# A change to a kernel

A Trainium2 kernel in raw Bass. Each change is traced through the code before it is run; then its result is given, and at the end why.

## The inputs

From the reference program:

~~~python
D_MODEL = 1024
BATCH = 1
SEQ = 256
DEPTH = 2
N_MIXERS = 4
PLE_DIM = 256
ALPHA = (2 * DEPTH) ** 0.25
BETA_INIT = (8 * DEPTH) ** -0.25
LN_EPS = 1e-5
GM_CHUNK = 128
GM_WIDTH = 2 * D_MODEL
GM_GROUPS = 8
FOX_HEADS = 16
FOX_HEAD_DIM = D_MODEL // FOX_HEADS
FOX_BLOCK = 128
GDN_HEADS = 8
GDN_DK = 128
GDN_DV = 128
GDN_CONV = 4
GDN_CHUNK = 64
SSD_INNER = 2 * D_MODEL
SSD_HEAD_DIM = 64
SSD_HEADS = SSD_INNER // SSD_HEAD_DIM
SSD_GROUPS = 4
SSD_STATE = 128
SSD_CONV = 4
SSD_CHUNK = 64
D_FF = 3584
N_EXPERTS = 8
TOP_K = 2
N_LAYERS_PER_MIXER = tuple((DEPTH - m + N_MIXERS - 1) // N_MIXERS for m in range(N_MIXERS))
N_DENSE = (DEPTH + 1) // 2
N_MOE = DEPTH // 2
kernel_name = "hybrid_interleaved_gmlp_fox_gdn_ssd_moe"
~~~

The reference program's inputs, by name, type and shape:

~~~text
x: float32 [1, 256, 1024]
p: float32 [2, 1, 256, 256]
ln_g: float32 [2, 2, 1024]
ln_b: float32 [2, 2, 1024]
gm_w_in: float32 [1, 1024, 4096]
gm_b_in: float32 [1, 4096]
gm_ln_g: float32 [1, 2048]
gm_ln_b: float32 [1, 2048]
gm_w_s: float32 [1, 8, 128, 128]
gm_b_s: float32 [1, 8, 128]
gm_w_out: float32 [1, 2048, 1024]
fox_w_in: float32 [1, 1024, 3088]
fox_b_f: float32 [1, 16]
fox_w_out: float32 [1, 1024, 1024]
gdn_w_in: float32 [0, 1024, 4112]
gdn_conv_w: float32 [0, 4, 3072]
gdn_a_log: float32 [0, 8]
gdn_dt_bias: float32 [0, 8]
gdn_norm_g: float32 [0, 128]
gdn_w_out: float32 [0, 1024, 1024]
ssd_w_in: float32 [0, 1024, 5152]
ssd_conv_w: float32 [0, 4, 3072]
ssd_conv_b: float32 [0, 3072]
ssd_dt_bias: float32 [0, 32]
ssd_a_log: float32 [0, 32]
ssd_d: float32 [0, 32]
ssd_norm_g: float32 [0, 2048]
ssd_w_out: float32 [0, 2048, 1024]
ffn_w_gate: float32 [1, 1024, 3584]
ffn_w_up: float32 [1, 1024, 3584]
ffn_w_down: float32 [1, 3584, 1024]
moe_w_router: float32 [1, 1024, 8]
moe_w_gate: float32 [1, 8, 1024, 3584]
moe_w_up: float32 [1, 8, 1024, 3584]
moe_w_down: float32 [1, 8, 3584, 1024]
ple_w_gate: float32 [2, 1024, 1024]
ple_b_gate: float32 [2, 1024]
ple_w_proj: float32 [2, 256, 1024]
~~~

## The kernel

This version passes the check below. Parts that the changes do not touch are left out, as marked.

~~~python
from contextlib import ExitStack
import concourse.bass as bass
from concourse import mybir
F32 = mybir.dt.float32
F32R = mybir.dt.float32r
BF16 = mybir.dt.bfloat16
I32 = mybir.dt.int32
ALU = mybir.AluOpType
ACT = mybir.ActivationFunctionType
AX = mybir.AxisListType.X
P = 128
W = 512
# ... lines 13 to 15 left out
CAP = 96
G3 = 32
LN_EPS = 1e-5
def build_trunk(nc, x, p, ln_g, ln_b, gm_w_in, gm_b_in, gm_ln_g, gm_ln_b, gm_w_s, gm_b_s, gm_w_out,
                fox_w_in, fox_b_f, fox_w_out, ffn_w_gate, ffn_w_up, ffn_w_down,
                moe_w_router, moe_w_gate, moe_w_up, moe_w_down, ple_w_gate, ple_b_gate, ple_w_proj, out):
    _, S, D = x.shape
    DEPTH = p.shape[0]
    PD = p.shape[3]
    T = S // P
    KD = D // P
    GW = gm_w_out.shape[1]
    GG = gm_w_s.shape[1]
    GC = GW // GG
    H = fox_b_f.shape[1]
    DH = D // H
    FA = DH + 2
    F = ffn_w_down.shape[1]
    NE = moe_w_router.shape[2]
    NJ = F // W
    ALPHA = float((2 * DEPTH) ** 0.25)
    assert T == 2 and D == 2 * W and F % W == 0 and GW == 4 * W and GC * 2 == W and PD == 2 * P
    assert gm_w_s.shape[2] == P and S == 2 * P
# ... lines 39 to 46 left out
    G_FOUT = G_FIN + 2 * N_FIN
    G_PROJ = G_FOUT + D // (2 * P)
    G_MOE = G_PROJ + 1
    G_EXP = G_BLK * NJ
    CYC = NE * G_EXP // RING
    ROUNDS = -(-S // CAP)
# ... lines 53 to 59 stand in the diff
    GIN_ORDER = [*range(N_GIN // 2, N_GIN), *range(N_GIN // 2)]
    LINE = 512
    base = (nc.sbuf_base + LINE - 1) // LINE * LINE
    cursor = [base]
    def at(name, shape, dt, offset=None):
# ... lines 65 to 67 left out
        if offset is None:
# ... lines 69 to 80 left out
    xh, nxt = at("xh", [P, T, D], F32R, hth_at)
    xl, _ = at("xl", [P, T, D], F32R, nxt)
# ... lines 83 to 91 left out
    pp1, nxt = at("pp1", [P, T, D], F32, par_a)
# ... lines 93 to 103 left out
    iota_i = keep("iota_i", [P, P], I32)
    iota = keep("iota", [P, P])
# ... lines 106 to 113 left out
    wf = keep("wf", [P, KD, H])
    wfh = keep("wfh", [P, KD, H], F32R)
    wfl = keep("wfl", [P, KD, H], F32R)
    wr = keep("wr", [P, KD, NE])
    wrh = keep("wrh", [P, KD, NE], F32R)
    wrl = keep("wrl", [P, KD, NE], F32R)
# ... lines 120 to 127 left out
    small_t = keep("small_t", [P, S])
    def route(name, shape, dt=F32):
        t, iota_nxt[0] = at(name, shape, dt, iota_nxt[0])
        return t
    iota_nxt = [iota_at]
# ... lines 133 to 139 stand in the diff
    den = route("den", [P, T])
    member = route("member", [P, T, NE])
    assert iota_nxt[0] <= iota_at + 4 * P
    prio = keep("prio", [P, NE])
    prio_i = keep("prio_i", [P, NE], I32)
    w_top = keep("w_top", [P, 2, T])
    member_b = keep("member_b", [P, T, NE], BF16)
    slots = keep("slots", [P, T, ROUNDS * NE])
    comb = keep("comb", [P, T, NE])
    cnt = keep("cnt", [P, 1])
    cnt_i = keep("cnt_i", [P, 1], I32)
# ... lines 151 to 156 left out
    acc, nxt = at("acc", [P, T, D], F32, ph)
# ... lines 158 to 168 left out
    every, e_nxt = at("every", [P, T, NE, CAP], F32R, nxt)
# ... lines 170 to 187 left out
    ps = [nc.alloc_psum_tensor(f"ps{i}", [P, W], F32) for i in range(8)]
# ... lines 189 to 204 left out
    sum_read = sem("sum_read")
# ... lines 206 to 225 left out
    acc_init = sem("acc_init")
# ... lines 227 to 232 left out
    small_copied = sem("small_copied")
# ... lines 234 to 250 left out
    lg_full = sem("lg_full")
    gap_ready = sem("gap_ready")
    gap_exp = sem("gap_exp")
    mem_ready = sem("mem_ready")
    rank_full = sem("rank_full")
    route_ready = sem("route_ready")
    xh_ready = sem("xh_ready")
    xl_ready = sem("xl_ready")
# ... lines 259 to 262 left out
    gx_full = sem("gx_full")
# ... lines 264 to 277 left out
    proj_copied = sem("proj_copied")
    sc_full = sem("sc_full")
    sc_added = sem("sc_added")
    dve_step = sem("dve_step")
# ... lines 282 to 301 left out
    def _(sp):
        g = [0]
        def load(src, by_rows=False):
# ... lines 305 to 309 left out
            dst = flat(raw[:, slot]) if by_rows else raw[:, slot]
            sp.dma_start(dst, src).then_inc(raw_landed[slot], 16)
# ... lines 312 to 328 left out
        def block_loads(first, g0, gate, up, j, skip=0):
            for n in range(skip, 4):
                wait_load(g0 + n, first + n, cols((gate, up)[n // 2], j * W, n % 2))
        def wait_load(gv, gs, src, by_rows=False):
            slot = gs % RAW
            sp.wait_ge(streams[0]["lo"], gv - RAW + 1)
            dst = flat(raw[:, slot]) if by_rows else raw[:, slot]
            sp.dma_start(dst, src).then_inc(raw_landed[slot], 16)
        def swiglu_loads(first, g0, gate, up, down, headed=False):
            block_loads(first, g0, gate, up, 0, 2 if headed else 0)
            with sp.Fori(1, NJ) as j:
                gj = sp.snap(g0 + 4 + (j - 1) * G_BLK)
                block_loads(first + 4, gj, gate, up, j)
                for k in range(2):
                    wait_load(gj + 4 + k, first + 8 + k, rows(down, (j - 1) * W + k * 2 * P), True)
            for k in range(2):
                wait_load(g0 + G_EXP - 2 + k, first + G_EXP - 2 + k, rows(down, (NJ - 1) * W + k * 2 * P), True)
# ... lines 346 to 369 left out
        for n in range(N_RING):
# ... lines 371 to 374 left out
            elif n < RING:
                sp.wait_ge(gx_full, 2 * KD)
# ... lines 377 to 379 left out
        sp.wait_ge(route_ready, 1)
        with sp.If(sp.value_load(cnt_i[0:1, 0:1], min_val=0, max_val=S) > CAP):
            for r in range(1, ROUNDS):
                for n in range(N_RING):
                    if n == RING - 2:
                        sp.wait_ge(gx_full, (r + 1) * (2 * KD))
# ... lines 386 to 399 left out
    def _(pool):
        step = [0]
        def seq(ins):
            step[0] += 1
            ins.then_inc(const_step, 1)
            pool.wait_ge(const_step, step[0])
        def bcast(dst, src, s):
            pool.dma_start(dst, src.partition_broadcast(P)).then_inc(s, 16)
        seq(pool.memset(ident[:, :], 0.0))
        seq(pool.affine_select(out=ident[:, :], in_=ident[:, :], compare_op=ALU.not_equal, fill=1.0, base=0,
                               pattern=[[-1, P]], channel_multiplier=1))
        seq(pool.memset(ones[:, :], 1.0))
        seq(pool.affine_select(out=upper[:, :], in_=ones[:, :], compare_op=ALU.is_ge, fill=0.0, base=0,
                               pattern=[[1, P]], channel_multiplier=-1))
        seq(pool.memset(mask_f[:, :], 0.0))
        seq(pool.affine_select(out=mask_f[:, :], in_=mask_f[:, :], compare_op=ALU.is_ge, fill=-1e30, base=0,
                               pattern=[[-1, P]], channel_multiplier=1))
        seq(pool.tensor_copy(mask[:, :], mask_f[:, :]))
# ... lines 418 to 424 stand in the diff
        pool.wait_ge(streams[0]["hi"], 1)
        bcast(b_in[:, GW:GW + W], gm_b_in[0, GW:GW + W], b_in_landed[0])
        pool.wait_ge(streams[0]["hi"], 2)
# ... lines 428 to 442 left out
        pool.affine_select(out=ws_t[:, :, :], in_=ws_t[:, :, :], compare_op=ALU.is_ge, fill=0.0, base=0,
                           pattern=[[0, GG], [1, P]], channel_multiplier=-1).then_inc(ws_masked, 1)
        def norms(dst, layer, s):
            for n in range(2):
                bcast(dst[:, 2 * n, :], ln_g[layer, n], s)
                bcast(dst[:, 2 * n + 1, :], ln_b[layer, n], s)
# ... lines 449 to 452 left out
        def rest_lo(g, which=0):
# ... lines 454 to 458 left out
            pool.tensor_tensor(split[:, ss, 1], raw[:, slot], split[:, ss, 0].bitcast(F32), ALU.subtract).then_inc(st["lo"], 1)
        rest_lo(G_FFN + 1)
        pool.wait_ge(streams[0]["used"], G_FFN)
        pool.dma_start(pn0[:, :, :], p[0, 0].rearrange("(m p) n -> p m n", p=P)).then_inc(pn_landed[0], 16)
# ... lines 463 to 472 stand in the diff
    def _(act):
        s0 = streams[0]
        def round_hi(g, which=0):
# ... lines 476 to 485 left out
            nc.scalar.copy(split[:, ss, 0], raw[:, slot]).then_inc(st["hi"], 1)
        def round_at(gv, gs, rv):
            act.wait_ge(raw_landed[gs % RAW], rv * 16)
            act.wait_ge(s0["used"], gv - SPL + 1)
            nc.scalar.copy(split[:, gs % SPL, 0], raw[:, gs % RAW]).then_inc(s0["hi"], 1)
        nt = [0, 0]
        def tp_hi(dst, n=W, which=0):
            st = streams[which]
            act.wait_ge(st["tp"], nt[which] + 1)
            bank = ps[6 + nt[which] % 2]
            nc.scalar.copy(dst, bank[:, 0:n].rearrange("p (c t) -> p c t", t=P)).then_inc(st["tp_hi"], 1)
# ... lines 497 to 511 left out
        def chunk_hi_of(half, c):
            act.wait_ge(raw_landed[half] if c == 3 else chunk_landed[3 * half + c], 16)
            nc.scalar.copy(split[:, half, 0, c, :], raw[:, half, c, :]).then_inc(s0["hi"] if c == 3 else chunk_hi, 1)
# ... lines 515 to 524 left out
        for i in range(N_GIN):
# ... lines 526 to 529 left out
            dst = u[:, :, nb:nb + W] if nb < GW else v[:, :, nb - GW:nb - GW + W]
            nc.scalar.activation(dst, dst, ACT.Gelu_apprx_tanh).then_inc(gm_gelu, 1)
# ... lines 532 to 547 left out
        for m in range(T):
            nc.scalar.mul(acc[:, m, :], h[:, m, :], ALPHA).then_inc(acc_init, 1)
# ... lines 550 to 561 left out
        with act.Fori(1, NJ) as j:
            gj = act.snap(g + 4 + (j - 1) * G_BLK)
            rj = act.snap((g + 4) // RAW + j)
# ... lines 565 to 572 left out
            for m in range(T):
                act.wait_ge(s0["tp"], j * T + (n_tp - T + m + 1))
                nc.scalar.copy(bth[:, :, m * P:(m + 1) * P],
                               ps[6 + m][:, :].rearrange("p (c t) -> p c t", t=P)).then_inc(s0["tp_hi"], 1)
            for k in range(4, 7):
                rnd(k)
        nt[0] += (NJ - 1) * T
# ... lines 580 to 587 stand in the diff
        def ple(which, g0, ready, last):
            st = streams[which]
            for nb in range(2):
                for k in range(2):
# ... lines 592 to 603 left out
        tile_hi(0)
        round_hi(G_PLE + 1)
        norm_sqrt(2, 1)
        round_hi(G_PLE + 2)
# ... lines 608 to 616 stand in the diff
        nc.scalar.copy(wrh[:, :, :], wr[:, :, :]).then_inc(small_split, 1)
        for i in range(N_FIN):
            round_hi(G_FIN + 2 * i + 2)
            round_hi(G_FIN + 2 * i + 3)
            act.wait_ge(s0["used"], G_FIN + 2 * i + 2)
            what, half = i // 2, i % 2
            for m in range(T):
                bank = ps[(i + 1) % 2 * 2 + m]
                if what < 2:
                    dst = (q_nat, k_nat)[what][:, m, half * (H // 2):(half + 1) * (H // 2), 0:DH]
                    src = bank[:, :].rearrange("p (h d) -> p h d", d=DH)
                    ins = nc.scalar.mul(dst, src, DH ** -0.5) if what == 0 else nc.scalar.copy(dst, src)
                else:
                    ins = nc.scalar.copy(v_nat[:, m, half * W:(half + 1) * W], bank[:, :])
                ins.then_inc(fin_copied, 1)
            if i == 0:
                small_out(1, 5, H)
            if i == 1:
                act.wait_ge(f_abs, 1)
                nc.scalar.activation(a_f[:, :, :], a_f[:, :, :], ACT.Exp, scale=-1.0).then_inc(f_exp, 1)
# ... lines 637 to 639 left out
        for s in range(H + 1):
            if s < H:
                act.wait_ge(at_qk, s + 1)
                nc.scalar.copy(qk_t[0:FA, s % 2, :], ps[6 + s % 2][0:FA, :]).then_inc(at_qkc, 1)
            if s >= 1:
# ... lines 645 to 648 left out
                for m, (a, b) in enumerate(((0, P), (P, 3 * P))):
                    nc.scalar.activation(prob[:, hd % 2, a:b], ps[hd % 2][:, a:b], ACT.Exp,
# ... lines 651 to 653 left out
        for m in range(T):
            tp_hi(pth1[:, :, m * P:(m + 1) * P], 2 * P)
        round_hi(G_FOUT + 3)
        round_hi(G_PROJ)
# ... lines 658 to 673 stand in the diff
                    n = half * KD + k
                    act.wait_ge(gx_full, done * (2 * KD) + (n + 1))
                    nc.scalar.copy(xt[:, k, half * NQ:(half + 1) * NQ], ps[GX_BANK[n]][:, 0:NQ]).then_inc(gx_act, 1)
        def unfold(ready, hi, fold, done):
            act.wait_ge(s0["used"], ready)
            nc.scalar.copy(ysh[0:CAP, 0:W], ps[2][0:CAP, :]).then_inc(hi, 1)
            nc.scalar.copy(ysh[0:CAP, W:W + 2 * P], ps[3][0:CAP, 0:2 * P])
            for q in range(3):
                nc.scalar.copy(y_fold[q * G3:(q + 1) * G3, :], ps[2 + q // 2][CAP:P, q % 2 * 2 * P:(q % 2 + 1) * 2 * P])\
                    .then_inc(fold, 1)
            act.wait_ge(fold, done)
            nc.scalar.copy(ysh[0:CAP, W + 2 * P:D], y_fold[0:CAP, :]).then_inc(hi, 1)
        def experts(r):
            used0, full0, fold0 = [0 if r is None else act.snap(r * n) for n in (N_RING, NE, 3 * NE)]
            for b in range(NB):
# ... lines 689 to 693 left out
                nc.scalar.activation(m_sg[:, 2 * P:NQ], ps[1][:, 0:P], ACT.Silu).then_inc(e_silu, 1)
                if j == 0 and e:
                    unfold(used0 + (G_MOE + down_at(b - 1) + 2), y_hi, y_folded, fold0 + 3 * e)
                if j == 1:
# ... lines 698 to 703 stand in the diff
            with act.Fori(1, ROUNDS) as r:
                unfold(act.snap(G_MOE + r * N_RING), y_hi, y_folded, act.snap(r * (3 * NE)))
                for m in range(T):
                    nc.scalar.copy(xh[:, m, :], h[:, m, :]).then_inc(xh_ready, 1)
                gathered(r)
# ... lines 709 to 719 left out
    def _(dve):
        s0 = streams[0]
        step = [0, 0]
        def seq(ins, which=0):
            s = (dve_step, dve_step2)[which]
            step[which] += 1
            ins.then_inc(s, 1)
            dve.wait_ge(s, step[which])
# ... lines 728 to 733 left out
        def rest_at(gv, gs):
            dve.wait_ge(s0["hi"], gv + 1)
            nc.vector.tensor_tensor(split[:, gs % SPL, 1], raw[:, gs % RAW], split[:, gs % SPL, 0].bitcast(F32),
                                    ALU.subtract).then_inc(s0["lo"], 1)
        nt = [0, 0]
        def tp_lo(dst, hi, n=W, which=0):
            st = streams[which]
            dve.wait_ge(st["tp_hi"], nt[which] + 1)
            bank = ps[6 + nt[which] % 2]
            nc.vector.tensor_tensor(dst, bank[:, 0:n].rearrange("p (c t) -> p c t", t=P), hi.bitcast(F32),
                                    ALU.subtract).then_inc(st["tp_lo"], 1)
# ... lines 745 to 767 left out
        def acc_stats(m, half, which=0):
            seq(nc.vector.bn_stats(stats[:, m, half, :], acc[:, m, half * W:(half + 1) * W]), which)
        def norm(k, total, par, n, which=0, meanwhile=None):
            for m in range(T):
# ... lines 772 to 785 left out
                for half in range(2):
                    part = slice(half * W, (half + 1) * W)
                    scale_bias(h, acc, m, part, par[:, 2 * n + 1, part]).then_inc(streams[which]["h"], 1)
# ... lines 789 to 792 left out
        def residual(k, g_end):
            def total(m, half):
# ... lines 795 to 799 left out
                nc.vector.scalar_tensor_tensor(out=acc[:, m, part], in0=h[:, m, part], scalar=ALPHA,
                                               in1=ps[2 * m + half][:, :], op0=ALU.mult, op1=ALU.add)\
                    .then_inc(sum_read, 1)
                dve.wait_ge(sum_read, (k - 1) * 2 * T + 2 * m + half + 1)
            return total
        def chunk_lo_of(half, c):
# ... lines 806 to 809 left out
            nc.vector.tensor_tensor(split[:, half, 1, c, :], raw[:, half, c, :], split[:, half, 0, c, :].bitcast(F32),
                                    ALU.subtract).then_inc(s0["lo"] if c == 3 else chunk_lo, 1)
# ... lines 812 to 825 left out
        def mix(q):
            dve.wait_ge(gm_gelu, N_GIN // 2 + q + 1)
            for m in range(T):
                dve.wait_ge(sv_full, q * T + m + 1)
                for k in range(2):
                    grp = 2 * q + k
                    part = u[:, m, grp * GC:(grp + 1) * GC]
                    nc.vector.scalar_tensor_tensor(out=part, in0=ps[4 + m][:, k * GC:(k + 1) * GC],
                                                   scalar=bs_t[:, grp:grp + 1], in1=part, op0=ALU.add,
                                                   op1=ALU.mult).then_inc(mixed, 1)
        for i in range(N_GIN):
# ... lines 837 to 845 left out
            for m in range(T):
                dst = u[:, m, nb:nb + W] if nb < GW else v[:, m, nb - GW:nb - GW + W]
# ... lines 848 to 891 left out
        def part_in(i, n0, gv, bank):
# ... lines 893 to 898 left out
            nc.vector.tensor_tensor(part, part, ps[bank][:, :], ALU.add).then_inc(part_added, 1)
# ... lines 900 to 910 left out
        dve.wait_ge(acc_init, T)
# ... lines 912 to 940 left out
        def ple(which, g0, pp, last):
# ... lines 942 to 944 left out
            for nb in range(2):
# ... lines 946 to 950 left out
                def bias(m):
                    nc.vector.tensor_tensor(sig[:, m, part], ps[2 * (1 - nb) + m][:, :], ple_b[:, which, part],
                                            ALU.add).then_inc(st["gb"], 1)
# ... lines 954 to 986 left out
        for i in range(N_FIN):
            rest_lo(G_FIN + 2 * i + 2)
            rest_lo(G_FIN + 2 * i + 3)
            if i == 1:
# ... lines 991 to 994 left out
                nc.vector.scalar_tensor_tensor(out=a_f[:, :, :], in0=z_f[:, :, :], scalar=-1.0, in1=z_f[:, :, :],
                                               op0=ALU.mult, op1=ALU.max).then_inc(f_abs, 1)
# ... lines 997 to 999 left out
                nc.vector.tensor_scalar(a_f[:, :, :], a_f[:, :, :], 1.0, None, ALU.add).then_inc(f_abs, 1)
# ... lines 1001 to 1005 left out
        for m in range(T):
# ... lines 1007 to 1009 left out
            nc.vector.tensor_scalar(k_nat[:, m, :, DH], c, -1.0, None, ALU.mult).then_inc(qk_ready, 1)
            nc.vector.memset(k_nat[:, m, :, DH + 1], 1.0).then_inc(qk_ready, 1)
        for s in range(1, H + 3):
# ... lines 1013 to 1027 left out
            if s >= 3:
                hd = s - 3
                dve.wait_ge(at_o, hd + 1)
                nc.vector.tensor_tensor(o_nat[:, :, hd * DH:(hd + 1) * DH],
                                        ps[4 + hd % 2][:, 0:T * DH].rearrange("p (m d) -> p m d", d=DH),
                                        rinv[:, hd % 2, :].rearrange("p (m a) -> p m a", a=1)
                                        .broadcast_to([P, T, DH]), ALU.mult).then_inc(at_on, 1)
# ... lines 1035 to 1041 left out
        rest_lo(G_PROJ)
        dve.wait_ge(ln1_landed, 64)
        norm(3, residual(2, G_PROJ), par_b, 0)
        def select(e):
# ... lines 1046 to 1097 stand in the diff
                    n = half * KD + k
                    dve.wait_ge(gx_full, done * (2 * KD) + (n + 1))
                    nc.vector.tensor_copy(xt[:, k, half * NQ:(half + 1) * NQ], ps[GX_BANK[n]][:, 0:NQ])\
                        .then_inc(gx_dve, 1)
        def unfold(hi, first, done):
            dve.wait_ge(hi, first)
            nc.vector.tensor_tensor(ysl[0:CAP, 0:W], ps[2][0:CAP, :], ysh[0:CAP, 0:W].bitcast(F32), ALU.subtract)\
                .then_inc(done, 1)
            dve.wait_ge(hi, first + 1)
            nc.vector.tensor_tensor(ysl[0:CAP, W:W + 2 * P], ps[3][0:CAP, 0:2 * P],
                                    ysh[0:CAP, W:W + 2 * P].bitcast(F32), ALU.subtract)
            nc.vector.tensor_tensor(ysl[0:CAP, W + 2 * P:D], y_fold[0:CAP, :],
                                    ysh[0:CAP, W + 2 * P:D].bitcast(F32), ALU.subtract).then_inc(done, 1)
        def add_weighted(m, half, bank):
            part = acc[:, m, half * W:(half + 1) * W]
            return nc.vector.scalar_tensor_tensor(out=part, in0=ps[bank][:, :], scalar=wcur[:, m:m + 1], in1=part,
                                                  op0=ALU.mult, op1=ALU.add)
        def add_scattered(first):
            for q in range(2 * T):
                dve.wait_ge(sc_full, first + (q + 1))
# ... lines 1118 to 1120 left out
        def experts(r):
# ... lines 1122 to 1140 left out
            for b in range(NB):
# ... lines 1142 to 1147 left out
                turn_hidden(b)
                if j == 0:
                    if r is not None or e:
                        dve.wait_ge(st_full, full0 + e)
# ... lines 1152 to 1160 stand in the diff
            with dve.Fori(1, ROUNDS) as r:
                unfold(y_hi, dve.snap(r * (2 * NE) - 1), y_lo)
# ... lines 1163 to 1172 stand in the diff
        unfold(last_hi, 1, last_lo)
        def last_total(m, half):
            dve.wait_ge(last_full, 2 * m + half + 1)
            seq(add_weighted(m, half, LAST_BANKS[2 * m + half]), 1)
        norm(1, last_total, par_b, 1, 1)
        ple(1, 0, pp1, 4)
    @block.tensor
    def _(pe):
        s0 = streams[0]
        def mm(o, a, b, start, stop):
            return nc.tensor.matmul(o, a, b, start=start, stop=stop)
        def mm3(o, ah, al, slot, c, start, stop):
            mm(o, ah, split[:, slot, 0, c], start, False)
            mm(o, ah, split[:, slot, 1, c], False, False)
            return mm(o, al, split[:, slot, 0, c], False, stop)
# ... lines 1188 to 1201 left out
        def cols_granules(g, banks, st=s0, g_of=None, fresh=None, between=None):
            for half in range(2):
                if fresh is not None:
                    pe.wait_ge(st["tp_lo"], fresh + T * (half + 1))
                pe.wait_ge(st["lo"], g + half + 1)
                for c in range(4):
                    k = 4 * half + c
                    for m in range(T):
                        tok = slice(m * P, (m + 1) * P)
# ... lines 1211 to 1215 left out
        def cols_by_tile(g, banks, fresh, st=s0, offset=0, between=None):
            for m in range(T):
                tok = slice(m * P, (m + 1) * P)
                for half in range(2):
                    pe.wait_ge(st["tp_lo"], fresh + 2 * m + half + 1)
# ... lines 1221 to 1230 left out
        def rows_granule(g, ah, al, k0, first, final, banks=(0, 1, 2, 3)):
            pe.wait_ge(s0["lo"], g + 1)
            for kk in range(2):
                for m in range(T):
                    tok = slice(m * P, (m + 1) * P)
# ... lines 1236 to 1239 left out
        def rows_last(g, ah, al, k0):
            pe.wait_ge(s0["lo"], g + 2)
            for m in range(T):
                tok = slice(m * P, (m + 1) * P)
# ... lines 1244 to 1333 left out
        fresh = nt[0]
        turn_tile(0)
        g = G_FFN
        def down(gv, gs, n0):
            pe.wait_ge(s0["lo"], gv + 2)
            for i in range(2 * T):
# ... lines 1340 to 1342 left out
                for kk in range(4):
                    tok = slice(m * P, (m + 1) * P)
# ... lines 1345 to 1375 left out
        for m in range(T):
            tok = slice(m * P, (m + 1) * P)
# ... lines 1378 to 1387 left out
        def ple(which, g0, fresh, between=None):
# ... lines 1389 to 1391 left out
            if which == 0:
                pe.wait_ge(proj_copied, 2 * T)
                cols_granules(g0 + 2, [0, 1], between=lambda: turn_half(0))
                return
            for m in range(T):
                tok = slice(m * P, (m + 1) * P)
                for k in range(KD):
                    if m == 0 and k % 4 == 0:
                        pe.wait_ge(st["lo"], g0 + 3 + k // 4)
                    last = mm3(ps[m][:, :], hth[:, k, tok], htl[:, k, tok], (offset + g0 + 2 + k // 4) % SPL,
                               k % 4, k == 0, k == KD - 1)
# ... lines 1403 to 1405 left out
        fresh = nt[0]
        turn_tile(0)
        pe.wait_ge(part_added, (NJ - 1) * 2 * T + 2)
        rows_granule(G_PLE, pth, ptl, 0, True, True, banks=(4, 5, 0, 1))
# ... lines 1410 to 1417 stand in the diff
                    if fresh is not None and k % 4 == 0:
                        pe.wait_ge(s0["tp_lo"], fresh + 2 * m + k // 4 + 1)
                    mm(o, wsh[:, k, :], hth[:, k, tok], k == 0, False)
# ... lines 1421 to 1429 stand in the diff
        def prefix(bank, n, src, upto, every):
            mm(ps[bank][:, 0:n], upto[:, :], src[:, 0, :], True, True)
            mm(ps[bank][:, n:2 * n], upto[:, :], src[:, 1, :], True, False)
            return mm(ps[bank][:, n:2 * n], every[:, :], src[:, 0, :], False, True)
        for i in range(N_FIN):
            if i >= 2:
                pe.wait_ge(fin_copied, T * (i - 1))
            cols_granules(G_FIN + 2 * i, [(i + 1) % 2 * 2, (i + 1) % 2 * 2 + 1], fresh=n_fin if i == 0 else None,
                          between={0: lambda: turn_half(1),
                                   1: lambda: small_turn(4, H, 1).then_inc(f_full, 1)}.get(i))
            if i == 0:
                pe.wait_ge(small_split, 4)
                small(5, H, wfh, wfl, None)
# ... lines 1443 to 1448 left out
        for s in range(H + 3):
# ... lines 1450 to 1458 left out
            if 0 <= s - 1 < H:
# ... lines 1460 to 1467 left out
                mm(ps[b][:, 2 * P:3 * P], ident_b[:, :], mask[:, :], False, True).then_inc(at_log, 1)
# ... lines 1469 to 1478 left out
            if s >= 3:
# ... lines 1480 to 1484 left out
                val = slice(hd * DH, (hd + 1) * DH)
                mm(ps[4 + b][:, 0:DH], prob_t[:, b, 0:P], v_nat[:, 0, val], True, True)
                mm(ps[4 + b][:, DH:2 * DH], prob_t[:, b, P:2 * P], v_nat[:, 0, val], True, False)
                mm(ps[4 + b][:, DH:2 * DH], prob_t[:, b, 2 * P:3 * P], v_nat[:, 1, val], False, True)\
# ... lines 1489 to 1498 left out
        turned()
        rows_last(G_FOUT + 2, hth, htl, 4)
        fresh = nt[0]
# ... lines 1502 to 1530 stand in the diff
            mm(ps[bank][:, :], sel_t[0:CAP, e % 2, tok], ysh[0:CAP, part], True, False)
            return mm(ps[bank][:, :], sel_t[0:CAP, e % 2, tok], ysl[0:CAP, part], False, True)
        def scatter(y_first, e):
# ... lines 1534 to 1537 left out
        def experts(r):
            land0, hid0, y0, sc0, sel0, gx0 = [0 if r is None else pe.snap(r * n)
                                               for n in (16 * CYC, NB, 2 * NE, 2 * T * NE, NE, KD)]
# ... lines 1541 to 1543 left out
            def gate_up(b):
                for half in range(2):
                    slot = landed(gu_at(b) + 2 * half)
                    assert landed(gu_at(b) + 2 * half + 1) == slot + 1
                    for c in range(4):
                        k = 4 * half + c
                        for t, q, n in PIECES:
                            grp, n0 = (t, q) if t < 3 else (q, 3)
                            tok = b // NJ * CAP + grp * G3
# ... lines 1553 to 1558 left out
            def down(b):
                pe.wait_ge(bt_ready, hid0 + (b + 1))
                for i in range(2):
                    slot = landed(down_at(b) + i)
                    for kk in range(2):
                        c = 2 * i + kk
                        for t, q, n in PIECES:
                            grp, n0 = (t, q) if t < 3 else (q, 3)
                            tok = m_bt[:, b % 2, grp, c, :] if c < 3 else m_bt[:, b % 2, 3, grp, :]
# ... lines 1568 to 1579 left out
            for b in range(NB + 1):
                e, j = divmod(b, NJ)
                if b < NB:
                    if b == 0:
                        pe.wait_ge(gx_act, gx0 + KD // 2)
                        pe.wait_ge(gx_dve, gx0 + KD // 2)
                    else:
                        pe.wait_ge(e_hid, hid0 + b)
                    if b == 1:
                        pe.wait_ge(gx_act, gx0 + KD)
                        pe.wait_ge(gx_dve, gx0 + KD)
                    gate_up(b)
                    if j == 1:
                        select_turn(e)
                        if e:
                            if r is not None or e > 1:
                                pe.wait_ge(sc_added, sc0 + 2 * T * (e - 1))
                            scatter(y0 + 2 * (e - 1), e - 1)
# ... lines 1598 to 1605 stand in the diff
            with pe.Fori(1, ROUNDS) as r:
# ... lines 1607 to 1614 stand in the diff
                if m == 0:
                    pe.wait_ge(last_lo, half + 1)
                scatter_part(LAST_BANKS[2 * m + half], m, half, NE - 1).then_inc(last_full, 1)
        n_h[0] = 0
# ... lines 1619 to 1640 left out
~~~

## The check

Each version is built for the chip and then run in the instruction-level simulator with its race detector on. The run must end, and the outputs must be finite and agree with the reference within bounds. A version can fail by a data race, a semaphore race, a deadlock, NaN or inf, wrong values, a read of memory that it has not written, or a refusal by the build. The simulator fills memory that was never written with NaN and refuses most reads of bytes that still belong to an earlier tile.

## Change 1, to the kernel above

~~~diff
--- before.py
+++ after.py
@@ -53,7 +53,7 @@
     NQ = CAP * 4
     assert G_EXP % RING == 0 and RING == RAW + 2 * SPL + 2 and ROUNDS * CAP >= S and CAP == 3 * G3
     RING_SLOT = (4, 5, 0, 1, 2, 3, 8, 9, 10, 11, 6, 7, 12, 13)
-    GX_BANK = (0, 1, 4, 5, 6, 7, 0, 1, 4, 5, 6, 7, 4, 5, 6, 7)
+    GX_BANK = (6, 7, 4, 5, 0, 1, 6, 7, 4, 5, 6, 7, 4, 5, 6, 7)
     LAST_BANKS = (4, 5, 0, 1)
     SC_BANK = (4, 5, 6, 7)
     PIECES = ((0, 0, 2), (1, 0, 2), (2, 0, 2), (3, 0, 1), (3, 1, 1), (0, 2, 1), (1, 2, 1), (2, 2, 1), (3, 2, 1))
@@ -133,7 +133,7 @@
     lg = route("lg", [P, T, NE])
     top8 = route("top8", [P, T, 8])
     eqk = route("eqk", [P, T, NE])
-    key = route("key", [P, T])
+    two8 = route("two8", [P, T, 8])
     sel1 = route("sel1", [P, T, NE])
     sel2 = route("sel2", [P, T, NE])
     gap = route("gap", [P, T])
@@ -418,7 +418,7 @@
         seq(pool.tensor_copy(upper_b[:, :], upper[:, :]))
         seq(pool.tensor_copy(ones_b[:, :], ones[:, :]))
         seq(pool.tensor_copy(ident_b[:, :], ident[:, :]))
-        seq(pool.iota(iota_i[:, :], pattern=[[1, P]], base=0, channel_multiplier=0))
+        seq(pool.iota(iota_i[:, :], pattern=[[1, P]], base=1, channel_multiplier=0))
         seq(pool.tensor_copy(iota[:, :], iota_i[:, :]))
         seq(pool.iota(prio_i[:, :], pattern=[[-1, NE]], base=NE, channel_multiplier=0))
         pool.tensor_copy(prio[:, :], prio_i[:, :]).then_inc(const_ready, 1)
@@ -463,10 +463,6 @@
         rest_lo(G_PLE + 1)
         pool.wait_ge(streams[0]["h"], 4 * T)
         pool.dma_start(pn1[:, :, :], p[1, 0].rearrange("(m p) n -> p m n", p=P)).then_inc(pn_landed[1], 16)
-        for m in range(T):
-            pool.wait_ge(xh_ready, m + 1)
-            pool.tensor_tensor(xl[:, m, :], h[:, m, :], xh[:, m, :].bitcast(F32), ALU.subtract)\
-                .then_inc(xl_ready, 1)
         rest_lo(0, 1)
         rest_lo(1, 1)
     @block.scalar
@@ -580,8 +576,8 @@
         for m in range(T):
             tp_hi(bth[:, :, m * P:(m + 1) * P])
         round_hi(g + G_EXP - 1)
-        def projected(g, pp, banks):
-            for i in range(2 * T):
+        def projected(g, pp, banks, of=range(2 * T)):
+            for i in of:
                 act.wait_ge(s0["used"], g + 1)
                 nc.scalar.copy(pp[:, i // 2, i % 2 * W:(i % 2 + 1) * W], ps[banks[i]][:, :])\
                     .then_inc(proj_copied, 1)
@@ -608,9 +604,9 @@
         projected(G_PLE, pp0, (4, 5, 0, 1))
         tile_hi(1)
         ple(0, G_PLE + 1, G_PLE + 3, G_PLE + 7)
-        def small_out(times, bank, n):
+        def small_out(times, bank, n, tok=slice(0, S)):
             act.wait_ge(small_full, times)
-            nc.scalar.copy(small_t[0:n, :], ps[bank][0:n, 0:S]).then_inc(small_copied, 1)
+            nc.scalar.copy(small_t[0:n, tok], ps[bank][0:n, tok]).then_inc(small_copied, 1)
         act.wait_ge(wf_landed, 16)
         nc.scalar.copy(wfh[:, :, :], wf[:, :, :]).then_inc(small_split, 1)
         act.wait_ge(wr_landed, 16)
@@ -658,16 +654,13 @@
         norm_sqrt(3, 0)
         tile_hi(0)
         norm_sqrt(3, 1)
+        projected(G_PROJ, pp1, (4, 5, 0, 1), range(T))
+        small_out(2, 2, NE, slice(0, P))
         tile_hi(1)
-        projected(G_PROJ, pp1, (4, 5, 0, 1))
-        small_out(2, 2, NE)
+        small_out(3, 2, NE, slice(P, S))
         for m in range(T):
             nc.scalar.copy(xh[:, m, :], h[:, m, :]).then_inc(xh_ready, 1)
-        act.wait_ge(gap_ready, 1)
-        nc.scalar.activation(gap[:, :], gap[:, :], ACT.Exp).then_inc(gap_exp, 1)
-        act.wait_ge(s0["h"], 2 * T * 4)
-        for m in range(T):
-            nc.scalar.mul(acc[:, m, :], h[:, m, :], ALPHA).then_inc(acc_init, 1)
+        projected(G_PROJ, pp1, (4, 5, 0, 1), range(T, 2 * T))
         def gathered(done):
             for half in range(2):
                 for k in range(0, KD, 2):
@@ -698,6 +691,10 @@
                     act.wait_ge(st_full, full0 + (e + 1))
                     nc.scalar.copy(sel_t[0:CAP, e % 2, :], ps[3][0:CAP, 0:S]).then_inc(st_copied, 1)
         gathered(0)
+        act.wait_ge(gap_ready, 1)
+        nc.scalar.activation(gap[:, :], gap[:, :], ACT.Exp).then_inc(gap_exp, 1)
+        for m in range(T):
+            nc.scalar.mul(acc[:, m, :], h[:, m, :], ALPHA).then_inc(acc_init, 1)
         experts(None)
         act.wait_ge(route_ready, 1)
         with act.If(act.value_load(cnt_i[0:1, 0:1], min_val=0, max_val=S) > CAP):
@@ -1046,52 +1043,59 @@
             for m in range(T):
                 ins = nc.vector.tensor_scalar(sel[:, m, :], iota[:, 0:CAP], slots[:, m, e], None, ALU.is_equal)
             ins.then_inc(sel_ready, 1)
-        def select_every(at_e):
-            for half in range(2):
+        def select_every(at_e, halves=range(2)):
+            for half in halves:
                 for m in range(T):
                     ramp = iota[:, 0:CAP].rearrange("p (a s) -> p a s", a=1).broadcast_to([P, 4, CAP])
                     slot = slots[:, m, at_e(half)].rearrange("p (e a) -> p e a", a=1).broadcast_to([P, 4, CAP])
                     ins = nc.vector.tensor_tensor(every[:, m, 4 * half:4 * half + 4, :], ramp, slot, ALU.is_equal)
                 ins.then_inc(every_ready, 1)
-        dve.wait_ge(lg_full, 1)
+        def rest_x(first):
+            for m in range(T):
+                dve.wait_ge(xh_ready, first + (m + 1))
+                nc.vector.tensor_tensor(xl[:, m, :], h[:, m, :], xh[:, m, :].bitcast(F32), ALU.subtract)\
+                    .then_inc(xl_ready, 1)
         dve.wait_ge(const_ready, 1)
-        seq(nc.vector.tensor_copy(lg[:, :, :], ps[3][:, 0:T * NE].rearrange("p (m e) -> p m e", e=NE)))
-        for m in range(T):
+        for m in range(T):
+            dve.wait_ge(lg_full, m + 1)
+            seq(nc.vector.tensor_copy(lg[:, m, :], ps[3][:, m * NE:(m + 1) * NE]))
             seq(nc.vector.max(top8[:, m, :], lg[:, m, :]))
-        nc.vector.tensor_tensor(gap[:, :], top8[:, :, 1], top8[:, :, 0], ALU.subtract).then_inc(gap_ready, 1)
+            seq(nc.vector.tensor_scalar(eqk[:, m, :], lg[:, m, :], top8[:, m, 0:1], 16.0, ALU.is_equal, ALU.mult))
+            seq(nc.vector.scalar_tensor_tensor(out=eqk[:, m, :], in0=lg[:, m, :], scalar=top8[:, m, 1:2],
+                                               in1=eqk[:, m, :], op0=ALU.is_equal, op1=ALU.add))
+            seq(nc.vector.tensor_tensor(eqk[:, m, :], eqk[:, m, :], prio[:, :], ALU.mult))
+            seq(nc.vector.max(two8[:, m, :], eqk[:, m, :]))
+            nc.vector.tensor_scalar(member_b[:, m, :], eqk[:, m, :], two8[:, m, 1:2], None, ALU.is_ge)\
+                .then_inc(mem_ready, 1)
         def wide(t):
             return t.rearrange("p (m a) -> p m a", a=1).broadcast_to([P, T, NE])
-        prios = prio[:, :].rearrange("p (a e) -> p a e", a=1).broadcast_to([P, T, NE])
-        def first(dst, rank, but=None):
-            seq(nc.vector.tensor_tensor(eqk[:, :, :], lg[:, :, :], wide(top8[:, :, rank]), ALU.is_equal))
-            if but is not None:
-                seq(nc.vector.tensor_tensor(eqk[:, :, :], eqk[:, :, :], but, ALU.is_gt))
-            seq(nc.vector.tensor_tensor(eqk[:, :, :], eqk[:, :, :], prios, ALU.mult))
-            seq(nc.vector.tensor_reduce(key[:, :], eqk[:, :, :], AX, ALU.max))
-            seq(nc.vector.tensor_tensor(dst, prios, wide(key[:, :]), ALU.is_equal))
-        first(sel1[:, :, :], 0)
-        first(sel2[:, :, :], 1, sel1[:, :, :])
-        nc.vector.tensor_tensor(member_b[:, :, :], sel1[:, :, :], sel2[:, :, :], ALU.add).then_inc(mem_ready, 1)
-        seq(nc.vector.tensor_tensor(member[:, :, :], sel1[:, :, :], sel2[:, :, :], ALU.add))
+        seq(nc.vector.tensor_tensor(member[:, :, :], eqk[:, :, :], wide(two8[:, :, 1]), ALU.is_ge))
+        nc.vector.tensor_tensor(gap[:, :], top8[:, :, 1], top8[:, :, 0], ALU.subtract).then_inc(gap_ready, 1)
         dve.wait_ge(rank_full, 1)
         ranks = ps[2][:, 0:T * NE].rearrange("p (m e) -> p m e", e=NE)
-        for m in range(T):
-            seq(nc.vector.tensor_tensor(slots[:, m, 0:NE], member[:, m, :], ranks[:, m, :], ALU.mult))
-            seq(nc.vector.tensor_scalar(slots[:, m, 0:NE], slots[:, m, 0:NE], -1.0, None, ALU.add))
-        seq(nc.vector.tensor_reduce(cnt[:, :], ps[2][:, T * NE:(T + 1) * NE], AX, ALU.max))
-        select_every(lambda half: slice(4 * half, 4 * half + 4))
-        dve.wait_ge(gap_exp, 1)
-        seq(nc.vector.tensor_scalar(den[:, :], gap[:, :], 1.0, None, ALU.add))
-        seq(nc.vector.reciprocal(w_top[:, 0, :], den[:, :]))
-        seq(nc.vector.tensor_tensor(w_top[:, 1, :], w_top[:, 0, :], gap[:, :], ALU.mult))
-        for m in range(T):
-            seq(nc.vector.tensor_scalar(comb[:, m, 0:NE], sel1[:, m, :], w_top[:, 0, m:m + 1], None, ALU.mult))
-            seq(nc.vector.scalar_tensor_tensor(out=comb[:, m, 0:NE], in0=sel2[:, m, :], scalar=w_top[:, 1, m:m + 1],
-                                               in1=comb[:, m, 0:NE], op0=ALU.mult, op1=ALU.add))
-        for r in range(1, ROUNDS):
-            seq(nc.vector.tensor_scalar(slots[:, :, r * NE:(r + 1) * NE], slots[:, :, 0:NE], float(-r * CAP), None,
-                                        ALU.add))
-        nc.vector.tensor_copy(cnt_i[:, :], cnt[:, :]).then_inc(route_ready, 1)
+        seq(nc.vector.tensor_tensor(slots[:, :, 0:NE], member[:, :, :], ranks, ALU.mult))
+        def first_experts(half):
+            return slice(4 * half, 4 * half + 4)
+        select_every(first_experts, (0,))
+        rest_x(0)
+        select_every(first_experts, (1,))
+        def route_weights():
+            seq(nc.vector.tensor_reduce(cnt[:, :], ps[2][:, T * NE:(T + 1) * NE], AX, ALU.max))
+            seq(nc.vector.tensor_tensor(sel1[:, :, :], eqk[:, :, :], wide(two8[:, :, 0]), ALU.is_equal))
+            seq(nc.vector.tensor_tensor(sel2[:, :, :], member[:, :, :], sel1[:, :, :], ALU.subtract))
+            dve.wait_ge(gap_exp, 1)
+            seq(nc.vector.tensor_scalar(den[:, :], gap[:, :], 1.0, None, ALU.add))
+            seq(nc.vector.reciprocal(w_top[:, 0, :], den[:, :]))
+            seq(nc.vector.tensor_tensor(w_top[:, 1, :], w_top[:, 0, :], gap[:, :], ALU.mult))
+            for m in range(T):
+                seq(nc.vector.tensor_scalar(comb[:, m, 0:NE], sel1[:, m, :], w_top[:, 0, m:m + 1], None, ALU.mult))
+                seq(nc.vector.scalar_tensor_tensor(out=comb[:, m, 0:NE], in0=sel2[:, m, :],
+                                                   scalar=w_top[:, 1, m:m + 1], in1=comb[:, m, 0:NE],
+                                                   op0=ALU.mult, op1=ALU.add))
+            for r in range(1, ROUNDS):
+                seq(nc.vector.tensor_scalar(slots[:, :, r * NE:(r + 1) * NE], slots[:, :, 0:NE], float(-r * CAP), None,
+                                            ALU.add))
+            nc.vector.tensor_copy(cnt_i[:, :], cnt[:, :]).then_inc(route_ready, 1)
         def gathered(done):
             for half in range(2):
                 for k in range(1, KD, 2):
@@ -1152,9 +1156,10 @@
                     select(slice(e, e + 1) if r is None else bass.ds(dve.snap(r * NE + e), 1))
                     if e:
                         unfold(y_hi, y0 + (2 * e - 1), y_lo)
+        gathered(0)
+        route_weights()
         dve.wait_ge(acc_init, 2 * T)
         weights(0)
-        gathered(0)
         experts(None)
         dve.wait_ge(route_ready, 1)
         with dve.If(dve.value_load(cnt_i[0:1, 0:1], min_val=0, max_val=S) > CAP):
@@ -1163,10 +1168,7 @@
                 add_scattered(dve.snap((r * NE - 1) * (2 * T)))
                 dve.wait_ge(sc_added, dve.snap(r * (2 * T * NE)))
                 weights(0)
-                for m in range(T):
-                    dve.wait_ge(xh_ready, r * T + (m + 1))
-                    nc.vector.tensor_tensor(xl[:, m, :], h[:, m, :], xh[:, m, :].bitcast(F32), ALU.subtract)\
-                        .then_inc(xl_ready, 1)
+                rest_x(dve.snap(r * T))
                 select_every(lambda half: bass.ds(dve.snap(r * NE + 4 * half), 4))
                 gathered(r)
                 experts(r)
@@ -1410,8 +1412,8 @@
         turn_tile(1)
         ple(0, G_PLE + 1, fresh)
         n_fin = nt[0] - T
-        def small(bank, n, wsh, wsl, fresh):
-            for m in range(T):
+        def small(bank, n, wsh, wsl, fresh, tiles=range(T)):
+            for m in tiles:
                 tok = slice(m * P, (m + 1) * P)
                 o = ps[bank][0:n, tok]
                 for k in range(KD):
@@ -1421,9 +1423,9 @@
                     mm(o, wsl[:, k, :], hth[:, k, tok], False, False)
                     last = mm(o, wsh[:, k, :], htl[:, k, tok], False, k == KD - 1)
             last.then_inc(small_full, 1)
-        def small_turn(bank, n, times):
+        def small_turn(bank, n, times, tiles=range(T)):
             pe.wait_ge(small_copied, times)
-            for m in range(T):
+            for m in tiles:
                 last = nc.tensor.transpose(ps[bank][:, m * n:(m + 1) * n], small_t[0:n, m * P:(m + 1) * P],
                                            ident[0:n, 0:n])
             return last
@@ -1502,29 +1504,42 @@
         turn_tile(0)
         pe.wait_ge(sum_read, 2 * T + 2)
         rows_granule(G_PROJ, pth1, ptl1, 0, True, True, banks=(4, 5, 0, 1))
+        pe.wait_ge(sum_read, 4 * T)
+        small(2, NE, wrh, wrl, fresh, (0,))
         turn_tile(1)
-        small(2, NE, wrh, wrl, fresh)
-        small_turn(3, NE, 2).then_inc(lg_full, 1)
-        pe.wait_ge(mem_ready, 1)
+        small_turn(3, NE, 2, (0,)).then_inc(lg_full, 1)
+        small(2, NE, wrh, wrl, fresh, (1,))
+        small_turn(3, NE, 3, (1,)).then_inc(lg_full, 1)
+        pe.wait_ge(mem_ready, T)
         prefix(2, NE, member_b, upper_b, ones_b)
         mm(ps[2][:, T * NE:(T + 1) * NE], ones_b[:, :], member_b[:, 0, :], True, False)
         mm(ps[2][:, T * NE:(T + 1) * NE], ones_b[:, :], member_b[:, 1, :], False, True).then_inc(rank_full, 1)
-        pe.wait_ge(xl_ready, T)
-        def gather(done, at_e):
+        def gather(done, at_e, x_at):
+            def products(half, k, x, first):
+                n = half * KD + k
+                for m in range(T):
+                    one = every[:, m, 4 * half:4 * half + 4, :].rearrange("p e s -> p (e s)")
+                    last = mm(ps[GX_BANK[n]][:, 0:NQ], x[:, m, k * P:(k + 1) * P], one, first and m == 0,
+                              not first and m == T - 1)
+                if not first:
+                    last.then_inc(gx_full, 1)
+            pe.wait_ge(xh_ready, x_at)
             for half in range(2):
                 pe.wait_ge(every_ready, at_e + half)
+                ahead = 6 * (1 - half)
+                for k in range(ahead):
+                    if k == 2:
+                        pe.wait_ge(proj_copied, 4 * T)
+                    products(half, k, xh, True)
+                if half == 0:
+                    pe.wait_ge(xl_ready, x_at)
                 for k in range(KD):
                     n = half * KD + k
-                    before = [b for b in range(n) if GX_BANK[b] == GX_BANK[n]]
-                    if before:
-                        b = before[-1]
+                    if k >= ahead:
+                        b = max(b for b in range(n) if GX_BANK[b] == GX_BANK[n])
                         pe.wait_ge((gx_act, gx_dve)[b % 2], done * KD + (b // 2 + 1))
-                    o = ps[GX_BANK[n]][:, 0:NQ]
-                    for m in range(T):
-                        one = every[:, m, 4 * half:4 * half + 4, :].rearrange("p e s -> p (e s)")
-                        mm(o, xh[:, m, k * P:(k + 1) * P], one, m == 0, False)
-                        last = mm(o, xl[:, m, k * P:(k + 1) * P], one, False, m == T - 1)
-                    last.then_inc(gx_full, 1)
+                        products(half, k, xh, True)
+                    products(half, k, xl, False)
         def scatter_part(bank, m, half, e):
             part = slice(half * W, (half + 1) * W)
             tok = slice(m * P, (m + 1) * P)
@@ -1598,8 +1613,7 @@
                         pe.wait_ge(st_copied, sel0 + (e + 1))
                 if b:
                     down(b - 1)
-        pe.wait_ge(proj_copied, 4 * T)
-        gather(0, 1)
+        gather(0, 1, T)
         experts(None)
         pe.wait_ge(route_ready, 1)
         with pe.If(pe.value_load(cnt_i[0:1, 0:1], min_val=0, max_val=S) > CAP):
@@ -1607,8 +1621,7 @@
                 pe.wait_ge(sc_added, pe.snap((r * NE - 1) * (2 * T)))
                 scatter(pe.snap(r * (2 * NE) - 2), NE - 1)
                 pe.wait_ge(sc_added, pe.snap(r * (2 * T * NE)))
-                pe.wait_ge(xl_ready, pe.snap((r + 1) * T))
-                gather(r, pe.snap(r * 2 + 1))
+                gather(r, pe.snap(r * 2 + 1), pe.snap((r + 1) * T))
                 experts(r)
         for m in range(T):
             for half in range(2):
~~~

### Trace

1. Hunks in order.
- `GX_BANK` is changed: PSUM banks of the 16 gather products.
- `key` becomes `two8` [P,T,8] in the `iota_at` overlay.
- `iota` gets base 1.
- Pool loses the `xl` subtraction.
- `projected` gets `of`; `small_out` gets `tok`.
- ScalarE tail: projection split in two, `small_out` 2 and 3, gap Exp and `acc` scaling moved after `gathered(0)`, the `h` wait removed.
- VectorE: per-tile routing, `rest_x`, `select_every` by halves, `route_weights` after `gathered(0)`.
- TensorE: `small` and `small_turn` by tile (banks 2, 3), `lg_full` twice, `mem_ready` to T, `gather` with six products opened ahead and an `x_at` wait.

2. Space for `two8`. The routes are seven of 64 B (`lg`, `top8`, `eqk`, `two8`, `sel1`, `sel2`, `member`) and two of 8 B: 464 of 512 B. Padded to 32 B each, 448 + 64 = 512, still within the assert. Padding to 64 B would give 576, but the old nine routes would have given that too. It fits.

3. Slot numbers. `upper` is inclusive, so `ranks` run from 1. `slots = member * rank` gives 0 for a non-member, and `iota[0:CAP]` is now 1..96. Rank 1 hits column 0, rank 96 hits column 95, 0 hits none. Round 1 subtracts 96: rank 97 becomes 1, non-members -96. Values agree.

4. Top-2 selection. `eqk` is 16 for the top logit, plus 1 for the second, times `prio` 8..1. With distinct logits the top holds at least 16 and the second at most 8, so `two8[0]` and `two8[1]` are those keys. With a tie at the top, both hold 17·prio, which the lower index wins. A tie for second is decided by `prio`. `sel2 = member - sel1` follows. Each key step is wrapped in `seq`, and `two8` is written by `max` before its reads. This closes.

5. Does `gather` open two groups in one bank? For half 0, k=0..5 use 6,7,4,5,0,1, all distinct. n=6 (bank 6) has b=0 and waits `gx_act` 1; n=7 has b=1 and waits `gx_dve` 1; n=8 (bank 4) has b=2 and waits `gx_act` 2; n=15 (bank 7) has b=13 and waits `gx_dve` 7. `first and m == 0` starts a group and the `xl` pass ends it. `gx_full` rises once per n, 16 in all, as `sp.wait_ge(gx_full, 2 * KD)` expects. Even n go to ScalarE, odd to VectorE, matching `b % 2`.

6. Earlier readers of those banks. Banks 6 and 7 were read by the transposed-tile copies; `small` for tile 1 waits `tp_lo` to `fresh + 4`. Banks 4,5,0,1 are guarded at `k == 2` by `proj_copied` 4·T = 8, and 4 + 2 + 2 increments reach it. Banks 0 and 1 are drained before `gate_up(0)`, which needs `gx_act` and `gx_dve` at 4, covering n=4 and 5.

7. `xh` lies at `hth_at`. `small_out(3, ...)` waits `small_full` 3, which follows the last `hth`/`htl` matmul, and the `xh` copies come after it. `rest_x` waits `xh_ready`, so the `xl` write is ordered too. `acc` scaling without the `h` wait: ScalarE has passed `tile_hi(1)`, whose transposes need the finished `h`, so `acc` was already read.

8. Deadlock check. TensorE waits `sum_read` 4·T = 8, the last of `(k - 1) * 2 * T + 2 * m + half + 1` for k=2; that depends on `norm_sqrt(3, 1)` at most, issued before `small_out(2)`. Gap Exp needs `gap_ready`, set before `rank_full` is waited for; VectorE waits `gap_exp` only after its own `gathered(0)`. ScalarE's `gathered(0)` needs only TensorE and the selections. No cycle appears.

9. `cnt` now reads `ps[2]` late, in `route_weights`. TensorE's visible next use of the expert path is `gate_up(0)`; the output banks of `gate_up` and `down` are left out, but `down(0)` comes after `e_hid` and `bt_ready`. VectorE reaches `turn_hidden` only after `route_weights`; the increments themselves are not printed. No fault is shown.

10. Bank 2 during the split router product. Tile 0 writes `ps[2][0:8, 0:128]`, ScalarE copies it, and `small_turn(3, NE, 2, (0,))` waits `small_copied` 2 before tile 1 writes columns 128..255. ScalarE's read and TensorE's next write are thus ordered. The new `first_mm` clears bits, not tile 0's data.

11. Bank 3 in the same split. `small_turn(3, NE, 2, (0,)).then_inc(lg_full, 1)` writes columns 0..7. VectorE then runs `dve.wait_ge(lg_full, m + 1)` with 1 and reads `ps[3][:, 0:8]`. TensorE goes on to `small(2, ..., (1,))` and `small_turn(3, NE, 3, (1,))`, writing `ps[3][:, 8:16]`. Does anything hold that second write until VectorE's read is done?

12. The waits TensorE meets between are `tp_lo` up to `fresh + 4` and `small_copied` 3. The `tp_lo` increments are from transposed-tile subtractions, which do not follow the `lg` read. `small_copied` 3 comes from ScalarE after `small_full` 3 and has no VectorE wait after `lg`. The first VectorE signal after the read that TensorE awaits is `mem_ready` T, placed after the second transpose. `seq` only touches `dve_step`. So the read of columns 0..7 and the write of columns 8..15 are unordered.

13. The bytes are disjoint, but both cover all 128 partitions of one bank. The Trainium skill (PSUM) says a TensorE write against a VectorE read in one bank and quadrant collides even at disjoint columns, and asks for semaphores by bank and quadrant. The old code wrote both tiles before its single `lg_full`, so it had no such pair. The likely timing favours the read, since `small` for tile 1 and a ScalarE copy stand before the write; that is no ordering.

14. The round path: `gather(r, r*2+1, (r+1)*T)` and `rest_x(r*T)` match counts 2 and T per round, and `sc_added` precedes both. That closes.

15. Weighing: arithmetic, counts and the gather pipeline hold. The one open pair is VectorE's tile-0 read of `ps[3]` against TensorE's tile-1 transpose into that bank, which no wait separates. It is expected to be reported as a PSUM bank conflict, unless the detector judges only overlap in time or in bytes.

Verdict before the run: it fails with a data race (chance of passing: 42 in 100).

### Result

The version failed with a data race.

~~~text
PsumBankConflict: PSUM bank conflict (core 0): PE WRITE(ps3) and the earlier DVE READ(ps3) both use PSUM bank 3, partitions 0-31, and nothing orders them: the earlier instruction is DVE instruction #437 and engine PE is only synchronized with DVE instructions through #436.
Prior Instruction I-4477 : DVE TensorCopy wait:S[lg_full]>=1 out=[dt.float32@lg_97_set:[[16, 128], [1, 8]]] in=[dt.float32@ps3_set:[[512, 128], [1, 8]]]  update:S[dve_step]++1
Current Instruction I-10222 :  PE Matmult wait:S[small_copied]>=3 out=[dt.float32@ps3_set+8:[[512, 128], [1, 8]]] in=[dt.float32@ident_70_set:[[128, 8], [1, 8]], dt.float32@small_t_96_set+128:[[256, 8], [1, 128]]] start_tensor_calc=True stop_tensor_calc=True is_transpose=True tile_size=(32, 128) tile_position=(0, 0)  update:S[lg_full]++1
  Fi
~~~

## Trying a fix

Steps 11 and 12 found this: the prior DVE TensorCopy (I-4477, `lg_full` >= 1) reads `ps3`, and PE's transpose (I-10222, `small_copied` >= 3) writes `ps3_set+8`. A repair must make PE await that read; `mem_ready` 1 follows it and needs only tile 0.

~~~diff
--- before.py
+++ after.py
@@ -1510,4 +1510,5 @@
         small_turn(3, NE, 2, (0,)).then_inc(lg_full, 1)
         small(2, NE, wrh, wrl, fresh, (1,))
+        pe.wait_ge(mem_ready, 1)
         small_turn(3, NE, 3, (1,)).then_inc(lg_full, 1)
         pe.wait_ge(mem_ready, T)
~~~

VectorE raises `mem_ready` to 1 after a `seq` chain that begins with the tile-0 read of `ps[3]`, so the second transpose follows that read. No cycle arises: tile 0's chain needs only `const_ready` and `lg_full` 1, which precedes the new wait. No count or space changes, and the later wait for T stands. The remaining risk is a later fault this early stop hid, likely in the moved `cnt` read or the gather banks. Chance of passing: 77 in 100.

The patched version passed the check.

The run confirms that the wait orders TensorE's second write of bank 3 behind VectorE's tile-0 read; the patched version was not run on a chip. The patch cures the fault. It gives up the overlap of that transpose with tile 0's remaining routing; the copy's own `dve_step` count would be tighter. Both uses of "needs only" before the run omit the preceding `norm(3, ...)` in VectorE's queue, which covers both tiles and is partly left out; the run ended, so no deadlock came of it. "A repair must make PE await that read" is too strict: a transpose of tile 1 into another bank that is free, with VectorE's tile-1 read moved there, would also end this conflict.

## Why change 1 failed

The deciding rule, borne out by the message, is that of the Trainium skill's PSUM page: order accesses by bank and quadrant, not by bytes. The kernel before the change wrote both tiles ahead of one `lg_full`, so VectorE's read could not begin between the two writes.

A run on a chip could go wrong: that page measures a collision, with wrong reads, even at disjoint columns, if the two overlap in time. That overlap is not run here.

The trace in hindsight. The trace's verdict was right. Steps 11 to 13 decide it. Step 5 is false in one count: "n=15 (bank 7) has b=13 and waits `gx_dve` 7". In the new `GX_BANK`, index 13 is bank 5; the last earlier bank 7 is index 11, so the wait is `gx_dve` 6. The conclusion there stands. Step 8 is also too narrow where it says that ScalarE's `gathered(0)` "needs only TensorE and the selections": the `xl` products wait `xl_ready`, so it needs VectorE's `rest_x` too, which waits only `xh_ready`, raised before it. It also needs VectorE's own `gathered(0)` copies, since TensorE waits `gx_dve` before it reuses their banks; those copies wait only `gx_full`, so no cycle follows.

Step 7 leans on the omitted `tile_hi`, step 8 on the omitted `norm_sqrt`, and step 9 on omitted expert banks. The result settles step 15's doubt: disjoint bytes are still reported. The patched version keeps the late `cnt` read and the reordered gather, so the simulator accepts those; on a chip they are not run.

To carry over. When one write-then-read handoff through a PSUM bank is split into per-tile handoffs, check that each later TensorE write to that bank is ordered after the other engine's earlier read wherever the two share a 32-partition quadrant, even when the columns are disjoint.
